# A change to a kernel

A Trainium2 kernel in Tile for eight cores. Each change is traced through the code before it is run; then its result is given, and at the end why.

## The inputs

From the reference program:

~~~python
D_MODEL = 1024
BATCH = 1
SEQ = 256
DEPTH = 1
GDN_HEADS = 8
GDN_DK = 128
GDN_DV = 128
GDN_CONV = 4
GDN_CHUNK = 64
NSA_HEADS = 8
NSA_GROUPS = 2
NSA_DH = 128
CMP_BLOCK = 32
CMP_STRIDE = 16
CMP_HIDDEN = 256
SEL_BLOCK = 64
SEL_TOPN = 16
WINDOW = 512
NSA_Q_BLOCK = 32
FORCE_BONUS = 1000.0
REL_BUCKETS = 32
REL_MAX_DIST = 1024
FFN_HIDDEN = ((8 * D_MODEL + 3 * 256 - 1) // (3 * 256)) * 256
NORM_EPS = 1e-6
GDN_QK_W = GDN_HEADS * GDN_DK
GDN_V_W = GDN_HEADS * GDN_DV
NSA_W = NSA_HEADS * NSA_DH
NSA_KV_W = NSA_GROUPS * NSA_DH
IN_SPLITS = (GDN_QK_W, GDN_QK_W, GDN_V_W, GDN_V_W, GDN_HEADS, GDN_HEADS,
             NSA_W, 6 * NSA_KV_W, 3 * NSA_HEADS, 2 * D_MODEL)
IN_WIDTH = sum(IN_SPLITS)
kernel_name = "hybrid_gdn_nsa_gated_merge_swiglu"
_drawn_inputs = setup_float32
def setup_float32(seed: int = 0) -> dict:
    key = jax.random.key(0)
    ks = jax.random.split(key, 21)
    L = DEPTH
    f32 = jnp.float32
    def nrm(k, shape, scale):
        return jax.random.normal(k, shape, f32) * scale
    dt = jnp.exp(jax.random.uniform(ks[5], (L, GDN_HEADS), f32, math.log(1e-3), math.log(1e-1)))
    return {
        "x": nrm(ks[0], (BATCH, SEQ, D_MODEL), 1.0),
        "norm1_w": 1.0 + nrm(ks[1], (L, D_MODEL), 0.02),
        "w_in": nrm(ks[2], (L, D_MODEL, IN_WIDTH), D_MODEL ** -0.5),
        "conv_w": nrm(ks[3], (L, GDN_CONV, 2 * GDN_QK_W + GDN_V_W), GDN_CONV ** -0.5),
        "a_log": jnp.log(jax.random.uniform(ks[4], (L, GDN_HEADS), f32, 1.0, 16.0)),
        "dt_bias": dt + jnp.log(-jnp.expm1(-dt)),
        "gdn_norm_w": 1.0 + nrm(ks[6], (L, GDN_DV), 0.02),
        "cmp_pe": nrm(ks[7], (L, 2, CMP_BLOCK, NSA_DH), 0.02),
        "cmp_w1": nrm(ks[8], (L, 2, CMP_BLOCK * NSA_DH, CMP_HIDDEN), (CMP_BLOCK * NSA_DH) ** -0.5),
        "cmp_w2": nrm(ks[9], (L, 2, CMP_HIDDEN, NSA_DH), CMP_HIDDEN ** -0.5),
        "q_norm_w": 1.0 + nrm(ks[10], (L, NSA_DH), 0.02),
        "k_norm_w": 1.0 + nrm(ks[11], (L, 3, NSA_DH), 0.02),
        "rel_bias": nrm(ks[12], (REL_BUCKETS, NSA_HEADS), 0.5),
        "w_proj_a": nrm(ks[13], (L, GDN_V_W, D_MODEL), GDN_V_W ** -0.5),
        "w_proj_b": nrm(ks[14], (L, NSA_W, D_MODEL), NSA_W ** -0.5),
        "w_out": nrm(ks[15], (L, D_MODEL, D_MODEL), D_MODEL ** -0.5),
        "norm2_w": 1.0 + nrm(ks[16], (L, D_MODEL), 0.02),
        "w_gate": nrm(ks[17], (L, D_MODEL, FFN_HIDDEN), D_MODEL ** -0.5),
        "w_up": nrm(ks[18], (L, D_MODEL, FFN_HIDDEN), D_MODEL ** -0.5),
        "w_down": nrm(ks[19], (L, FFN_HIDDEN, D_MODEL), FFN_HIDDEN ** -0.5),
    }
def setup_float32(seed=0):
    import zlib
    import numpy as np
    out = dict(_drawn_inputs(seed))
    spreads = {}
    factors = {'norm1_w': 4.28,
     'gdn_norm_w': 8.0,
     'cmp_pe': 43.521,
     'q_norm_w': 8.0,
     'k_norm_w': 8.0,
     'norm2_w': 13.517,
     'rel_bias': 4.98}
    for name, (base, spread) in spreads.items():
        noise = np.random.default_rng([zlib.crc32(name.encode()), seed]).standard_normal(out[name].shape)
        drawn = base * np.exp(spread * noise) if base else spread * noise
        out[name] = jnp.asarray(drawn.astype(out[name].dtype))
    for name, factor in factors.items():
        out[name] = (out[name] * factor).astype(out[name].dtype)
    return out
def setup_inputs():
    return {k: jnp.asarray(v).astype(jnp.bfloat16) for k, v in setup_float32(0).items()}
~~~

## The kernel

This version passes the check below. Parts that the changes do not touch are left out, as marked.

~~~python
import numpy as np
import ml_dtypes
import concourse.bass as bass
import concourse.tile as tile
from concourse import mybir
AF = mybir.ActivationFunctionType
OP = mybir.AluOpType
AX = mybir.AxisListType
F32 = mybir.dt.float32
BF = mybir.dt.bfloat16
NEG = -1e30
EPS = 1e-6
GROUPS = [list(range(8))]
BUCKET_EDGES = [16, 21, 27, 35, 46, 59, 77, 99, 128, 166, 216]
def input_shard_spec():
    ax = ("core_a", "core_b", "hbm")
    return {
        "a_log": (None, ax),
        "dt_bias": (None, ax),
        "rel_bias": (None, ax),
        "norm2_w": (None, ax),
        "cmp_pe": (None, "core_b", "hbm", None),
# ... lines 23 to 30 left out
class _InOrder:
    def __init__(self, tc, eng):
        self._tc, self._eng, self._last = tc, eng, None
    def pin(self, ins):
        if self._last is not None:
            self._tc.add_manual_dep(
                ins,
                self._last.name,
                mybir.DependencyInfo(mybir.DependencyClass.NoSync, mybir.DependencyReason.DATA),
                reason="program order",
            )
        self._last = ins
# ... lines 43 to 45 left out
            def index():
                block = self._tc.nc.cur_bb.bb.instructions
                seen = len(block)
                r = f()
                for ins in list(block)[seen:]:
                    self.pin(ins)
                return r
            return index
        def call(*a, **k):
            r = f(*a, **k)
            if r is not None and hasattr(r, "ins"):
                self.pin(r.ins)
            return r
        return call
def _consts():
# ... lines 61 to 66 left out
    def blk(n):
        return (i[:, None] // n) == (i[None] // n)
    m8 = blk(8)
    m32 = blk(32) & ~blk(8)
    m128 = ~blk(32)
    valid = np.zeros((128, 2))
    valid[:, 0] = i >= 31
    valid[:, 1] = 1
    mlo8 = np.where(m8 & (i[:, None] > i[None]), 0.0, NEG)
    big = np.concatenate([anti, upper, mask_lo, mask_up, mlo8, m32, m128, valid], 1)
    dist = 255 - np.arange(512)
    d = np.maximum(dist, 0)
# ... lines 79 to 82 left out
def kernel(tc, ins, outs):
    nc = tc.nc
    V, S, T, G, SY = (_InOrder(tc, e) for e in (nc.vector, nc.scalar, nc.tensor, nc.gpsimd, nc.sync))
# ... lines 86 to 93 left out
    ):
        def t_(shape, dt, name):
            return sb.tile(shape, dt, name=name)
        def pg(name, dt=F32, n=512):
            return ps.tile([128, n], dt, name=name, tag="g", bufs=4)
        def pn(name, dt=F32, n=512):
            return ps.tile([128, n], dt, name=name, tag="n", bufs=4)
        def send(cc, dst, src, recv, mode, pattern, sizes):
            inc = cc.remote_dma_broadcast_einops(dst, src, remote_sem=recv, sizes=sizes, **{mode: pattern})
            trig = next(i for i in reversed(nc.cur_bb.bb.instructions) if "RemoteDMABroadcast" in type(i).__name__ or "Broadcast" in type(i).__name__)
            G.pin(trig)
            return inc
        def exchange(name, dst, src, mode="repeat", pattern="R p f -> S p R f", sizes=None):
            with tc.collective(replica_groups=GROUPS, shared_outs=[dst], sems=1, stream=name) as cc:
                (recv,) = cc.sems
                inc = send(cc, dst, src, recv, mode, pattern, sizes)
                cc.wait_inc(recv, inc, acquire=[dst])
        def exchange2(name, pairs, pattern, sizes):
            dsts = [d for d, _ in pairs]
            with tc.collective(replica_groups=GROUPS, shared_outs=dsts, sems=1, stream=name) as cc:
                (recv,) = cc.sems
                inc = sum(send(cc, d, p, recv, "repeat", pattern, sizes) for d, p in pairs)
                cc.wait_inc(recv, inc, acquire=dsts)
        AGP = ("repeat", "R (q k) f -> S (R q) k f", {"k": 8})
# ... lines 118 to 139 left out
        gdram = nc.dram_tensor("gdram", [1, 512], BF)
        grow = t_([1, 512], BF, "grow")
        c1src = ins["cmp_w1"][0, 0].rearrange("(r p) c -> p r c", p=128)
        def wload(tile_ap, off, n=128):
            SY.dma_start(out=tile_ap, in_=w_in[0, :, bass.ds(off, n)].rearrange("(k p) c -> p k c", p=128))
        SY.dma_start(out=x[0][:], in_=ins["x"][0, 0:128, :])
        S.dma_start(out=x[1][:], in_=ins["x"][0, 128:256, :])
        S.dma_start(out=ident[:], in_=id_d[:])
        spid = SY.partition_id()
        S.dma_start(out=va[:], in_=ins["norm1_w"][:, :].rearrange("o (k p) -> (o k) p", p=128))
        S.preload_act_table_set("natural_log_exp_and_others")
        G.dma_start(out=hp2[:, 0:1], in_=ins["a_log"][:, :].to_broadcast([128, 1]))
        G.dma_start(out=hp2[:, 1:2], in_=ins["dt_bias"][:, :].to_broadcast([128, 1]))
# ... lines 153 to 155 left out
        SY.dma_start(
            out=vc_[:],
            in_=ins["conv_w"][0].rearrange("t (s c) -> t s c", s=3)[:, :, bass.ds(spid * 128, 128)],
        )
        SY.dma_start(out=cb[:], in_=big_d[:])
# ... lines 161 to 178 left out
        def loads_b():
            SY.dma_start(out=gdram[:, :], in_=grow[:])
            SY.dma_start(out=hk[:], in_=bass.AP(gdram[:, :].tensor, 0, [[1, 128], [1, 384]]))
        wz = t_([128, 512], BF, "wz")
        V.memset(wz[:], 0.0)
# ... lines 184 to 190 left out
        tpid = T.partition_id()
        gpid = G.partition_id()
        pads = []
        for nm_ in "kqv":
# ... lines 195 to 205 left out
        m128 = cb[:, 768:896]
        valid = cb[:, 896:898]
        def rsqrt(out_ap, in_ap, n):
            G.tensor_tensor(out=out_ap, in0=in_ap, in1=mhalf[0:in_ap.shape[0], 0:n], op=OP.pow)
        def warm(n):
            wp = pg("warm")
            for _ in range(n):
                T.matmul(wp[:], lhsT=wz[:, 0:128], rhs=wz[:], start=True, stop=True)
# ... lines 214 to 226 left out
        def xsl(k):
            b, i = slot[k]
            return xps[b][:, i * 256:(i + 1) * 256]
# ... lines 230 to 234 left out
        vx = t_([128, 2], F32, "vx")
        V.tensor_scalar(vx[:], ssx[:], 1.0 / 1024, EPS, OP.mult, OP.add)
        rsqrt(rstd[:], vx[:], 2)
        G.dma_start(out=vb[4:5, :], in_=ins["k_norm_w"][0, bass.ds((gpid % 4) // 2 + 1, 1), :])
        for k in (4, 5, 6):
            S.activation(hT[:, k, :], xsl(k), AF.Copy, scale=n1T[:, k:k + 1])
        for k in (0, 1, 2, 3):
            V.tensor_scalar(hT[:, k, :], xsl(k), n1T[:, k:k + 1], None, OP.mult)
# ... lines 243 to 252 left out
        for r in range(4, 8):
            S.activation(cdg[:, r, :], ident[:], AF.Copy, scale=cwT[:, r:r + 1])
        for r in range(0, 4):
            G.tensor_scalar(cdg[:, r, :], ident[:], cwT[:, r:r + 1], None, OP.mult)
# ... lines 257 to 260 left out
        for r in range(8, 12):
            G.tensor_scalar(cdg[:, r, :], ident[:], cwT[:, r:r + 1], None, OP.mult)
        G.tensor_copy(hTh[:], hT[:, :, bass.ds(gpid % 2 * 128, 128)])
        G.tensor_copy(rstdh[:], rstd[:, bass.ds(gpid % 2, 1)])
        xs = t_([128, 2, 128], BF, "xs")
        def proj(w, part=None, pp=None):
            pp = pn("pp") if pp is None else pp
            ks = korder if part is None else korder[4 * part:4 * part + 4]
            for k in ks:
                T.matmul(pp[:, 0:256], lhsT=w[:, k, :], rhs=hT[:, k, :], start=(k == korder[0]), stop=(k == korder[-1]))
            return pp if part == 0 else pp[:, 0:256]
# ... lines 272 to 282 left out
        za = t_([128, 2], F32, "za")
        V.tensor_scalar(za[:], abf[:, :, bass.ds(vpid, 1)].rearrange("p a o -> p (a o)"), hp2[:, 1:2], None, OP.add)
        nab = t_([128, 2], F32, "nab")
        V.scalar_tensor_tensor(nab[:], za[:], -1.0, za[:], OP.mult, OP.min)
# ... lines 287 to 298 left out
        def conv(pad, tap0):
            cp = pg("cp")
            for i in range(4):
                T.matmul(cp[:, 0:256], lhsT=cdg[:, tap0 + i, :], rhs=pad[:, i:i + 256], start=(i == 0), stop=(i == 3))
            return cp[:, 0:256]
        def silu2(cp, out_ap, nm):
            th = wk.tile([128, 256], F32, name="th" + nm, tag="th", bufs=3)
            S.activation(th[:], cp, AF.Tanh, scale=0.5)
            V.scalar_tensor_tensor(out_ap, th[:], 1.0, cp, OP.add, OP.mult)
        cpk = conv(pads[0], 4)
        ppq = proj(wq_, 1, ppq)
        sp = t_([128, 2], F32, "sp")
        V.scalar_tensor_tensor(sp[:], za[:], 0.0, lz[:], OP.max, OP.add)
        gd = t_([128, 2], F32, "gd")
        V.tensor_scalar(gd[:], sp[:], nega[:, 0:1], None, OP.mult)
# ... lines 314 to 316 left out
        gsel = t_([128, 2, 4], F32, "gsel")
        V.tensor_copy(gsel[:, :, 0:1], abf[:, :, bass.ds(vpid + 8, 1)])
        V.tensor_copy(gsel[:, :, 1:4], abf[:, :, bass.ds(vpid * 3 + 24, 3)])
        silu2(cpk, kqT[:, 0, :], "k")
        sqkq = t_([128, 2, 256], BF, "sqkq")
# ... lines 322 to 329 left out
        def masked(m):
            return m.unsqueeze(1).to_broadcast([128, 2, 128])
        dlo8 = t_([128, 2, 128], F32, "dlo8")
        V.tensor_tensor(dlo8[:], rwv, masked(mlo8), OP.add)
        V.tensor_tensor(pads[1][:, 3:259], ppq, rbc[:], OP.mult)
        kkp = pn("kkp")
# ... lines 336 to 341 left out
        sgt = t_([128, 2, 4], F32, "sgt")
        S.activation(sgt[:], gsel[:], AF.Tanh, scale=0.5)
        ppv = proj(wv_, None, pg("ppv"))
        cpq = conv(pads[1], 0)
        dlo = t_([128, 2, 128], F32, "dlo")
        dup = t_([128, 2, 128], F32, "dup")
        sg = t_([128, 2, 4], F32, "sg")
        ssk = t_([128, 2], F32, "ssk")
        rks = t_([128, 2], F32, "rks")
# ... lines 351 to 353 left out
        for c in range(2):
            S.activation(dlo8[:, c, :], dlo8[:, c, :], AF.Exp, bias=gc[:, c:c + 1])
        V.tensor_scalar(sg[:], sgt[:], 0.5, 0.5, OP.mult, OP.add)
        sgv = t_([128, 2], F32, "sgv")
        V.tensor_scalar(ssk[:], ssp[:, 0:2], 4 * EPS, None, OP.add)
        V.reciprocal(rks[:], ssk[:])
        V.tensor_tensor(arow[:], sg[:, :, 0], rks[:], OP.mult)
        rsqrt(rk[:], ssk[:], 2)
        Am = t_([128, 2, 128], BF, "Am")
# ... lines 363 to 365 left out
        NT = t_([128, 2, 128], BF, "NT")
# ... lines 367 to 369 left out
        thq = wk.tile([128, 256], F32, name="thq", tag="th", bufs=3)
        S.activation(thq[:], cpq, AF.Tanh, scale=0.5)
        for c in range(2):
            V.scalar_tensor_tensor(A8[:, c, :], kkv[:, c, 0, :], arow[:, c:c + 1], dlo8[:, c, :], OP.mult, OP.mult)
# ... lines 374 to 387 left out
        eq = t_([128, 2], F32, "eq")
        vec = t_([128, 21], F32, "vec")
        gw2 = t_([128, 1], F32, "gw2")
        zs = t_([128, 2, 128], F32, "zs")
        wpa = t_([128, 8, 128], BF, "wpa")
# ... lines 393 to 397 left out
        def gate(ap):
            G.memset(ap, 0.0)
        def loads_kv():
            gate(wmg[0:1, 0, 0, 0:1])
            wload(wmg[:, :, 0, :], spid * 128 + 6696)
        def loads_cmp():
            gate(wmg[0:1, 0, 1, 0:1])
            wload(wmg[:, :, 1, :], spid * 128 + 7720)
            SY.dma_start(out=wpb[:], in_=ins["w_proj_b"][0].rearrange("(p k) c -> p k c", k=8))
            SY.dma_start(out=wpa[:], in_=ins["w_proj_a"][0].rearrange("(p k) c -> p k c", k=8))
            SY.dma_start(out=wot[:], in_=ins["w_out"][0].rearrange("(p k) c -> p k c", k=8))
            SY.dma_start(out=wfg[:], in_=ins["w_gate"][0].rearrange("(k p) c -> p k c", p=128))
            SY.dma_start(out=wfu[:], in_=ins["w_up"][0].rearrange("(k p) c -> p k c", p=128))
            loads_down(0)
        def loads_down(m):
            mm = 128 if m < 2 else 96
            wd = ins["w_down"][0].rearrange("(r h) c -> h r c", h=352)
            if m > 0:
                gate(wfd[0:1, m, 0, 0:1])
            SY.dma_start(out=wfd[0:mm, m, :, :], in_=wd[m * 128:m * 128 + mm, :, :])
# ... lines 418 to 422 left out
        def ftile(n=128):
            ft[0] += 1
            return wk.tile([128, n], BF, name=f"f{ft[0]}", tag=f"f{n}", bufs=14)
        def cp_(c, out_ap, in_ap, scale=None):
            if c == 0:
                if scale is None:
                    V.tensor_copy(out_ap, in_ap)
                else:
                    V.tensor_scalar(out_ap, in_ap, scale, None, OP.mult)
            elif scale is None:
                S.copy(out_ap, in_ap)
            else:
                S.activation(out_ap, in_ap, AF.Copy, scale=scale)
        def gdn():
            N = [A8[:, c, :] for c in range(2)]
# ... lines 438 to 474 left out
            for c in range(2):
# ... lines 476 to 482 left out
                if c == 0:
                    G.tensor_tensor(brk[:], sg[:, :, 0], rk[:], OP.mult)
                    G.tensor_scalar(hbrk[:], brk[:], 0.5, None, OP.mult)
                yield
# ... lines 487 to 498 left out
            for c in range(2):
# ... lines 500 to 507 left out
                if c == 1:
                    tkp = pg("tkp", BF, 1024)
                    T.transpose(tkp[:, 0:128], kqT[:, 0, 0:128], ident[:])
                    for c in range(2):
                        T.transpose(tkp[:, (1 + c) * 128:(2 + c) * 128], v2T[:, c * 128:(c + 1) * 128], ident[:])
                    S.activation(rv[:, 0, :], tkp[:, 128:256], AF.Copy, scale=hbrk[:, 0:1])
                    S.activation(rv[:, 1, :], tkp[:, 256:384], AF.Copy, scale=hbrk[:, 1:2])
                    S.activation(kdec[:], tkp[:, 0:128], AF.Copy, scale=ekd[:, 0:1])
                yield
            p = pg("r7")
            xt = X2[0][:, 128:256]
            T.matmul(p[:, 0:128], lhsT=xt, rhs=A128[:, 0, :], start=True, stop=True)
            T.matmul(p[:, 128:256], lhsT=A128[:, 0, :], rhs=xt, start=True, stop=True)
            n0 = ftile(256)
            u0 = ftile(128)
            V.tensor_scalar(n0[:], p[:, 0:256], -1.0, None, OP.mult)
            pu = pg("r7u")
            T.matmul(pu[:, 0:128], lhsT=xt, rhs=rv[:, 0, :], start=True, stop=True)
            S.copy(u0[:], pu[:, 0:128])
            yield
            p1 = pg("r7b")
            xt1 = X2[1][:, 128:256]
            T.matmul(p1[:, 0:128], lhsT=xt1, rhs=A128[:, 1, :], start=True, stop=True)
            T.matmul(p1[:, 128:256], lhsT=A128[:, 1, :], rhs=xt1, start=True, stop=True)
            n1 = ftile(256)
            S.activation(n1[:], p1[:, 0:256], AF.Copy, scale=-1.0)
            yield
            p = pg("r8")
            T.matmul(p[:, 128:256], lhsT=n0[:, 0:128], rhs=n0[:, 128:256], start=True, stop=True)
            T.matmul(p[:, 0:128], lhsT=ident[:], rhs=u0[:], start=True, stop=False)
            T.matmul(p[:, 0:128], lhsT=n0[:, 128:256], rhs=u0[:], start=False, stop=True)
            w0 = ftile(256)
            V.tensor_copy(w0[:], p[:, 0:256])
            yield
            p1 = pg("r8b")
            T.matmul(p1[:, 256:384], lhsT=n1[:, 0:128], rhs=n1[:, 128:256], start=True, stop=True)
            T.matmul(p1[:, 0:256], lhsT=ident[:], rhs=X2[1][:], start=True, stop=False)
            T.matmul(p1[:, 0:128], lhsT=n1[:, 128:256], rhs=X2[1][:, 0:128], start=False, stop=False)
            T.matmul(p1[:, 128:256], lhsT=X2[1][:, 0:128], rhs=n1[:, 128:256], start=False, stop=True)
            yx = ftile(384)
            S.copy(yx[:], p1[:, 0:384])
            yield
            vn = t_([128, 2, 128], BF, "vn")
            p = pg("r9")
            T.matmul(p[:, 0:128], lhsT=ident[:], rhs=w0[:, 0:128], start=True, stop=False)
            T.matmul(p[:, 0:128], lhsT=w0[:, 128:256], rhs=w0[:, 0:128], start=False, stop=True)
            V.tensor_copy(vn[:, 0, :], p[:, 0:128])
            yield
            p1 = pg("r9b")
            T.matmul(p1[:, 0:128], lhsT=ident[:], rhs=yx[:, 128:256], start=True, stop=False)
            T.matmul(p1[:, 0:128], lhsT=yx[:, 0:128], rhs=yx[:, 256:384], start=False, stop=True)
            xt1 = ftile(128)
            S.copy(xt1[:], p1[:, 0:128])
            yield
            stp = pg("stp")
            T.matmul(stp[:, 0:128], lhsT=kdec[:], rhs=vn[:, 0, :], start=True, stop=True)
            st = t_([128, 128], BF, "st")
            V.tensor_copy(st[:], stp[:, 0:128])
            otp = pg("otp")
            T.matmul(otp[:, 0:128], lhsT=Pm[:, 0, :], rhs=vn[:, 0, :], start=True, stop=True)
            o0 = t_([128, 128], F32, "o0")
            S.copy(o0[:], otp[:, 0:128])
            yield
            sso = t_([128, 2], F32, "sso")
            vo = t_([128, 2], F32, "vo")
            ro = t_([128, 2], F32, "ro")
            qse = t_([128, 128], F32, "qse")
            def norm_out(c, o):
                j2 = wk.tile([128, 128], BF, name="junko", tag="junko")
                S.activation(j2[:], o, AF.Square, accum_out=sso[:, c:c + 1])
                G.tensor_scalar(vo[:, c:c + 1], sso[:, c:c + 1], 1.0 / 128, eq[:, c:c + 1], OP.mult, OP.add)
                rsqrt(ro[:, c:c + 1], vo[:, c:c + 1], 1)
            def finish_out(os):
                yv = [ftile(128) for _ in range(2)]
                for c in range(2):
                    V.scalar_tensor_tensor(yv[c][:], os[c][:], ro[:, c:c + 1], zs[:, c, :], OP.mult, OP.mult)
                for c in range(2):
                    ytp = pg("ytp", BF, 1024)
                    T.transpose(ytp[:, 0:128], yv[c][:], ident[:])
                    V.tensor_scalar(ya[c][:], ytp[:, 0:128], gw2[:, 0:1], None, OP.mult)
            ksp = pg("ksp")
            T.matmul(ksp[:, 0:128], lhsT=kqT[:, 0, 128:256], rhs=st[:], start=True, stop=True)
            w1 = t_([128, 128], BF, "w1")
            V.scalar_tensor_tensor(w1[:], ksp[:, 0:128], nsc1[:, 0:1], rv[:, 1, :], OP.mult, OP.add)
            qsp = pg("qsp")
            T.matmul(qsp[:, 0:128], lhsT=kqT[:, 1, 128:256], rhs=st[:], start=True, stop=True)
            yield
            S.activation(qse[:], qsp[:, 0:128], AF.Copy, scale=egc[:, 1:2])
            yield
            v1p = pg("v1p")
            T.matmul(v1p[:, 0:128], lhsT=xt1[:], rhs=w1[:], start=True, stop=True)
            V.tensor_copy(vn[:, 1, :], v1p[:, 0:128])
            yield
            o1p = pg("o1p")
            T.matmul(o1p[:, 0:128], lhsT=Pm[:, 1, :], rhs=vn[:, 1, :], start=True, stop=True)
            o1 = t_([128, 128], F32, "o1")
            V.tensor_tensor(o1[:], o1p[:, 0:128], qse[:], OP.add)
            yield
            norm_out(0, o0[:])
            norm_out(1, o1[:])
            yield
            finish_out((o0, o1))
            yield
        pT = t_([128, 8, 128], BF, "pT")
        mgp = []
        sgm = t_([128, 2, 256], F32, "sgm")
        def mgates2(b_):
            mr = wk.tile([128, 256], F32, name="mr", tag="mr")
            V.tensor_tensor(mr[:], mgp[b_][:, 0:256], rbc[:], OP.mult)
            mt = wk.tile([128, 256], F32, name="mt", tag="mt")
            S.activation(mt[:], mr[:], AF.Tanh, scale=0.5)
            G.tensor_scalar(sgm[:, b_, :], mt[:], 0.5, 0.5, OP.mult, OP.add)
        def nsa():
            kvp = pn("kvp")
            def kvmm(ks):
                for k in ks:
                    T.matmul(kvp[:, 0:256], lhsT=hTh[:, k, :], rhs=wkv[:, k, :, :].rearrange("p a c -> p (a c)"), start=(k == 0), stop=(k == 7))
            kvmm(range(2))
            V.tensor_tensor(pads[2][:, 3:259], ppv, rbc[:], OP.mult)
            V.tensor_tensor(dlo[:], rwv, masked(mlo), OP.add)
            yield
            kvmm(range(2, 8))
            ssn = t_([128, 1], F32, "ssn")
            j3 = wk.tile([128, 128], BF, name="junkk", tag="junko")
            S.activation(j3[:], kvp[:, 0:128], AF.Square, scale=rstdh[:, 0:1], accum_out=ssn[:])
            yield
            vk = t_([128, 1], F32, "vk")
            V.tensor_scalar(vk[:], ssn[:], 1.0 / 128, EPS, OP.mult, OP.add)
            V.scalar_tensor_tensor(dup[:], rwv, -1.0, masked(mup), OP.mult, OP.add)
            rkn = t_([128, 1], F32, "rkn")
            rsqrt(rkn[:], vk[:], 1)
            crp = proj(wcr, 0)
            for c in range(2):
                S.activation(dlo[:, c, :], dlo[:, c, :], AF.Exp, bias=gc[:, c:c + 1])
            for c in range(2):
                S.activation(dup[:, c, :], dup[:, c, :], AF.Exp, bias=ngc[:, c:c + 1])
            yield
            crp = proj(wcr, 1, crp)
            for c in range(2):
                V.scalar_tensor_tensor(Am[:, c, :], kkv[:, c, 0, :], arow[:, c:c + 1], dlo[:, c, :], OP.mult, OP.mult)
                G.tensor_tensor(A32[:, c, :], Am[:, c, :], m32, OP.mult)
            yield
            vbt = pn("vbt", BF, 1024)
            T.transpose(vbt[:, 0:21], vb[:], ident[0:21, 0:21])
            V.tensor_copy(vec[:], vbt[:, 0:21])
            kn = t_([128, 128], BF, "kn")
            V.tensor_scalar(kn[:], kvp[:, 0:128], rkn[:, 0:1], rstdh[:, 0:1], OP.mult, OP.mult)
            pay1 = t_([128, 256], BF, "pay1")
            S.activation(pay1[:, 128:256], kvp[:, 128:256], AF.Copy, scale=rstdh[:, 0:1])
            yield
            qp = pn("qp")
            def tokmm(p, w, a, ks):
                for k in ks:
                    T.matmul(p[:, a * 128:(a + 1) * 128], lhsT=hT[:, k, a * 128:(a + 1) * 128], rhs=w[:, k, :], start=(k == 0), stop=(k == 7))
            tokmm(qp, wnq, 0, range(8))
            craw = t_([128, 256], F32, "craw")
            V.tensor_tensor(craw[:], crp, rbc[:], OP.mult)
            knp = pn("knp", BF, 1024)
            T.transpose(knp[:, 0:128], kn[:], ident[:])
            yield
            tokmm(qp, wnq, 1, range(8))
            rpe = t_([128, 16, 16], BF, "rpe")
            V.tensor_tensor(rpe[:], craw[:].rearrange("p (n r) -> p r n", r=16), vec[:, 5:21].unsqueeze(2).to_broadcast([128, 16, 16]), OP.add)
            S.activation(pay1[:, 0:128], knp[:, 0:128], AF.Copy, scale=vec[:, 4:5])
            ev1 = t_([128, 8, 256], BF, "ev1")
            exchange("kv", ev1[:], pay1[:])
            loads_kv()
            ssqn = t_([128, 2], F32, "ssqn")
            for a_ in range(2):
                j4 = wk.tile([128, 128], BF, name="junkq", tag="junko")
                S.activation(j4[:], qp[:, a_ * 128:(a_ + 1) * 128], AF.Square, scale=rstd[:, a_:a_ + 1], accum_out=ssqn[:, a_:a_ + 1])
            yield
            cpv = conv(pads[2], 8)
            V.scalar_tensor_tensor(kqT[:, 1, :], thq[:], 1.0, cpq, OP.add, OP.mult)
            vq = t_([128, 2], F32, "vq")
            V.tensor_scalar(vq[:], ssqn[:], 1.0 / 128, EPS, OP.mult, OP.add)
            rq = t_([128, 2], F32, "rq")
            rsqrt(rq[:], vq[:], 2)
            yield
            cmpp = pn("cmpp")
            for j in range(2):
                for r in range(16):
                    T.matmul(cmpp[:, j * 16:(j + 1) * 16], lhsT=cw1[r // 8][:, r % 8, j * 128:(j + 1) * 128], rhs=rpe[:, r, :], start=(r == 0), stop=(r == 15))
            thv = wk.tile([128, 256], F32, name="thv", tag="th", bufs=3)
            S.activation(thv[:], cpv, AF.Tanh, scale=0.5)
            V.scalar_tensor_tensor(v2T[:], thv[:], 1.0, cpv, OP.add, OP.mult)
            sq_ = t_([128, 2], F32, "sq_")
            V.scalar_tensor_tensor(sq_[:], rq[:], 128 ** -0.5, rstd[:], OP.mult, OP.mult)
            yield
            pay2 = t_([128, 32], F32, "pay2")
            V.tensor_copy(pay2[:], cmpp[:, 0:32])
            ev2 = t_([128, 8, 32], F32, "ev2")
            exchange("cmp", ev2[:], pay2[:])
            loads_cmp()
            S.activation(ekd[:], gc[:, 0:1], AF.Exp, bias=gc[:, 2:3], scale=-1.0)
            S.activation(egc[:], gc[:, 0:2], AF.Exp)
            yield
            qn = t_([128, 2, 128], BF, "qn")
            for a in range(2):
                V.tensor_scalar(qn[:, a, :], qp[:, a * 128:(a + 1) * 128], sq_[:, a:a + 1], None, OP.mult)
            qtp = pn("qtp", BF, 1024)
            for a in range(2):
                T.transpose(qtp[:, a * 128:(a + 1) * 128], qn[:, a, :], ident[:])
            yield
            qT = t_([128, 256], BF, "qT")
            V.tensor_scalar(qT[:], qtp[:, 0:256], vec[:, 2:3], None, OP.mult)
            G.tensor_tensor(sqkq[:, 1, :], kqT[:, 1, :], kqT[:, 1, :], OP.mult)
            hid = t_([128, 2, 2, 15], F32, "hid")
            v4 = gpid // 4 * 4
            for v_ in range(2):
                h0 = ev2[:, bass.ds(v4 + 2 * v_, 1), :].rearrange("p o (j n) -> p (o j) n", n=16)
                h1 = ev2[:, bass.ds(v4 + 2 * v_ + 1, 1), :].rearrange("p o (j n) -> p (o j) n", n=16)
                G.tensor_tensor(hid[:, v_, :, :], h0[:, :, 0:15], h1[:, :, 1:16], OP.add)
            G.tensor_tensor(sgv[:], sg[:, :, 1], valid, OP.mult)
            G.tensor_scalar(gw2[:], vec[:, 0:1], 0.5, None, OP.mult)
            for a in range(2):
                G.tensor_copy(xs[:, a, :], x[a][:, bass.ds(gpid * 128, 128)])
            for c in range(2):
                T.matmul(kkv[:, c, 1, :], lhsT=kqT[:, 0, c * 128:(c + 1) * 128], rhs=kqT[:, 1, c * 128:(c + 1) * 128], start=True, stop=True)
            yield
            ssq_ = pn("ssq_")
            for c in range(2):
                T.matmul(ssq_[:, c:1 + c], lhsT=sqkq[:, 1, c * 128:(c + 1) * 128], rhs=ones1[:], start=True, stop=True)
            V.tensor_scalar(eq[:], ssq_[:, 0:2], 4 * EPS, EPS * 128, OP.add, OP.mult)
            V.scalar_tensor_tensor(nsc1[:], arow[:, 1:2], -1.0, egc[:, 1:2], OP.mult, OP.mult)
            yield
            t4 = tpid // 4 * 4
            def ev(w, half, kv):
                return ev1[:, bass.ds(t4 + 2 * w + half, 1), kv * 128:(kv + 1) * 128].rearrange("p o c -> p (o c)")
            l0 = pn("l0")
            for w in range(2):
                o = l0[:, w * 128:(w + 1) * 128]
                T.matmul(o, lhsT=anti, rhs=hk[:, 128:256], start=True, stop=False)
                T.matmul(o, lhsT=qT[:, 0:128], rhs=ev(w, 0, 0), start=False, stop=True)
            nm = t_([128, 2, 3], F32, "nm")
            V.tensor_reduce(out=nm[:, 0, 1:3], in_=l0[:, 0:256].rearrange("p (w s) -> p w s", w=2), axis=AX.X, op=OP.max, negate=True)
            thh = t_([128, 2, 2, 15], F32, "thh")
            S.activation(thh[:], hid[:], AF.Tanh, scale=0.5)
            hs = t_([128, 2, 2, 15], BF, "hs")
            V.scalar_tensor_tensor(hs[:].rearrange("p a b c -> p (a b c)"), thh[:].rearrange("p a b c -> p (a b c)"), 1.0, hid[:].rearrange("p a b c -> p (a b c)"), OP.add, OP.mult)
            V.tensor_tensor(Pm[:, 0, :], kkv[:, 0, 1, :], dup[:, 0, :], OP.mult)
            sums = t_([128, 2, 3], F32, "sums")
            pr0 = t_([128, 2, 128], BF, "pr0")
            pr1 = t_([128, 2, 256], BF, "pr1")
            prc = t_([128, 2, 15], BF, "prc")
            yield
            l1 = pn("l1")
            def l1mm(w):
                T.matmul(l1[:, w * 256:(w + 1) * 256], lhsT=anti, rhs=hk[:, 0:256], start=True, stop=False)
                for half in range(2):
                    T.matmul(l1[:, w * 256 + half * 128:w * 256 + (half + 1) * 128], lhsT=qT[:, 128:256], rhs=ev(w, half, 0), start=False, stop=(half == 1))
            def exp0(w):
                S.activation(pr0[:, w, :], l0[:, w * 128:(w + 1) * 128], AF.Exp, bias=nm[:, 0, 1 + w:2 + w], accum_out=sums[:, 0, 1 + w:2 + w])
            l1mm(0)
            kcp = pn("kcp")
            for v_ in range(2):
                for j in range(2):
                    T.matmul(kcp[0:15, v_ * 128:(v_ + 1) * 128], lhsT=hs[:, v_, j, :], rhs=cw2[:, v_, j, :], start=(j == 0), stop=(j == 1))
            l1mm(1)
            exp0(0)
            ssc = t_([15, 1], F32, "ssc")
            j5 = wk.tile([128, 128], BF, name="junkc", tag="junko")
            S.activation(j5[0:15, :], kcp[0:15, 0:128], AF.Square, scale=0.5, accum_out=ssc[:])
            exp0(1)
            vcn = t_([15, 1], F32, "vcn")
            V.tensor_scalar(vcn[:], ssc[:], 1.0 / 128, EPS, OP.mult, OP.add)
            rc = t_([15, 1], F32, "rc")
            rsqrt(rc[:], vcn[:], 1)
            V.tensor_reduce(out=nm[:, 1, 1:3], in_=l1[:, 0:512].rearrange("p (w s) -> p w s", w=2), axis=AX.X, op=OP.max, negate=True)
            V.tensor_tensor(Pm[:, 1, :], kkv[:, 1, 1, :], dup[:, 1, :], OP.mult)
            yield
            kcn = t_([15, 128], BF, "kcn")
            V.tensor_scalar(kcn[:], kcp[0:15, 0:128], rc[:, 0:1], 0.5, OP.mult, OP.mult)
            for w in range(2):
                S.activation(pr1[:, w, :], l1[:, w * 256:(w + 1) * 256], AF.Exp, bias=nm[:, 1, 1 + w:2 + w], accum_out=sums[:, 1, 1 + w:2 + w])
            vc = t_([15, 128], BF, "vc")
            S.activation(vc[:], kcp[0:15, 128:256], AF.Copy, scale=0.5)
            rsm = t_([128, 2, 3], F32, "rsm")
            cf = t_([128, 2, 3], F32, "cf")
            V.reciprocal(rsm[:, 0, 1:3], sums[:, 0, 1:3])
            V.tensor_tensor(cf[:, 0, 1:3], rsm[:, 0, 1:3], sg[:, 0, 2:4], OP.mult)
            for w in range(2):
                G.tensor_scalar(pr0[:, w, :], pr0[:, w, :], cf[:, 0, 1 + w:2 + w], None, OP.mult)
            yield
            kctp = pn("kctp", BF, 1024)
            T.transpose(kctp[:, 0:15], kcn[:], ident[0:15, 0:15])
            kcT = t_([128, 15], BF, "kcT")
            V.tensor_scalar(kcT[:], kctp[:, 0:15], vec[:, 3:4], None, OP.mult)
            yield
            lc = pn("lc")
            for a in range(2):
                o = lc[:, 16 * a:15 + 16 * a]
                b0 = 159 if a == 0 else 31
                T.matmul(o, lhsT=anti, rhs=hk[:, b0:b0 + 225:16], start=True, stop=False)
                T.matmul(o, lhsT=qT[:, a * 128:(a + 1) * 128], rhs=kcT[:], start=False, stop=True)
            zp = pn("zp")
            tokmm(zp, wgz, 0, range(8))
            V.tensor_reduce(out=nm[:, :, 0], in_=lc[:, 0:32].rearrange("p (w s) -> p w s", w=2)[:, :, 0:15], axis=AX.X, op=OP.max, negate=True)
            for a in range(2):
                S.activation(prc[:, a, :], lc[:, 16 * a:15 + 16 * a], AF.Exp, bias=nm[:, a, 0:1], accum_out=sums[:, a, 0:1])
            V.reciprocal(rsm[:, 1, 1:3], sums[:, 1, 1:3])
            V.tensor_tensor(cf[:, 1, 1:3], rsm[:, 1, 1:3], sg[:, 1, 2:4], OP.mult)
            for w in range(2):
                V.tensor_scalar(pr1[:, w, :], pr1[:, w, :], cf[:, 1, 1 + w:2 + w], None, OP.mult)
            yield
            ptp = pn("ptp", BF, 1024)
            for w in range(2):
                T.transpose(ptp[:, w * 128:(w + 1) * 128], pr0[:, w, :], ident[:])
            ptp2 = pn("ptp2", BF, 1024)
            for w in range(2):
                for s2 in range(2):
                    T.transpose(ptp2[:, (2 * w + s2) * 128:(2 * w + s2 + 1) * 128], pr1[:, w, s2 * 128:(s2 + 1) * 128], ident[:])
            tokmm(zp, wgz, 1, range(8))
            V.reciprocal(rsm[:, :, 0], sums[:, :, 0])
            V.tensor_tensor(cf[:, :, 0], rsm[:, :, 0], sgv[:], OP.mult)
            V.tensor_tensor(prc[:], prc[:], cf[:, :, 0:1].to_broadcast([128, 2, 15]), OP.mult)
            zr = t_([128, 2, 128], F32, "zr")
            thz = t_([128, 2, 128], F32, "thz")
            V.tensor_tensor(zr[:], zp[:, 0:256].rearrange("p (a c) -> p a c", a=2), rstd[:].unsqueeze(2).to_broadcast([128, 2, 128]), OP.mult)
            S.copy(pT[:, 0:2, :].rearrange("p a b -> p (a b)"), ptp[:, 0:256])
            S.activation(thz[:], zr[:], AF.Tanh, scale=0.5)
            yield
            S.copy(pT[:, 2:6, :].rearrange("p a b -> p (a b)"), ptp2[:, 0:512])
            V.scalar_tensor_tensor(zs[:].rearrange("p a c -> p (a c)"), thz[:].rearrange("p a c -> p (a c)"), 1.0, zr[:].rearrange("p a c -> p (a c)"), OP.add, OP.mult)
            yield
            ptc = pn("ptc", BF, 1024)
            for a in range(2):
                T.transpose(ptc[0:15, a * 128:(a + 1) * 128], prc[:, a, :], ident[:])
            V.tensor_copy(pT[0:15, 6:8, :].rearrange("p a b -> p (a b)"), ptc[0:15, 0:256])
            yield
            ybp = [pn("ybp") for _ in range(2)]
            for t in range(2):
                for w in range(2):
                    for s2 in range(1 + t):
                        T.matmul(ybp[t][:, 0:128], lhsT=ev(w, s2, 1), rhs=pT[:, 2 * t + (1 + t) * w + s2, :], start=(w == 0 and s2 == 0), stop=False)
            for t in range(2):
                T.matmul(ybp[t][:, 0:128], lhsT=vc[:], rhs=pT[0:15, 6 + t, :], start=False, stop=True)
            for t in range(2):
                S.copy(yb[:, t, :], ybp[t][:, 0:128])
            yield
        def gates():
            for b_ in range(2):
                mp = pg("mp")
                mgp.append(mp)
                for k in range(8):
                    T.matmul(mp[:, 0:256], lhsT=wmg[:, k, b_, :], rhs=hT[:, k, :], start=(k == 0), stop=(k == 7))
                    if k % 2 == 1:
                        yield
        steps = {"n": nsa(), "g": gdn(), "m": gates()}
        for step in "ng" * 8 + "gn" * 5 + "ngggg" + "ngmg" + "ngnggm" + "ngmgnm" + "nmnmnmg":
            next(steps[step], None)
        for c in range(2):
            exchange2(f"y{c}", [(evb[c][:], yb[:, c, :]), (eva[c][:], ya[c][:])], AGP[1], AGP[2])
        loads_down(2)
        for gen in steps.values():
            for _ in gen:
                pass
        for b_ in range(2):
            mgates2(b_)
        S.preload_act_table_set("silu_and_others")
        mx = [t_([128, 128], BF, f"mx{c}") for c in range(2)]
        evm = [t_([128, 8, 128], BF, f"evm{c}") for c in range(2)]
        h2 = [t_([128, 128], BF, f"h2{c}") for c in range(2)]
        evh = [t_([128, 8, 128], BF, f"evh{c}") for c in range(2)]
        x2b = [t_([128, 128], BF, f"x2b{c}") for c in range(2)]
        pay5 = [t_([128, 1], F32, f"pay5{c}") for c in range(2)]
        ev5 = [t_([128, 8, 1], F32, f"ev5{c}") for c in range(2)]
        r2 = [t_([128, 1], F32, f"r2{c}") for c in range(2)]
        act = [t_([128, 3, 128], BF, f"act{c}") for c in range(2)]
        eact = [[t_([128, 8, 128], BF, f"eact{c}{m}") for m in range(3)] for c in range(2)]
        x2t = [t_([128, 128], F32, f"x2t{c}") for c in range(2)]
        ob = [t_([128, 128], BF, f"ob{c}") for c in range(2)]
        evo = [t_([128, 8, 128], BF, f"evo{c}") for c in range(2)]
        tmb = [t_([128, 128], F32, f"tmb{c}") for c in range(2)]
        def mstage(t, b_):
            mp = pn("mstage")
            wt, ev = ((wpa, eva), (wpb, evb))[b_]
            for k in range(8):
                T.matmul(mp[:, 0:128], lhsT=wt[:, k, :], rhs=ev[t][:, k, :], start=(k == 0), stop=(k == 7))
            if b_ == 1:
                V.tensor_tensor(tmb[t][:], mp[:, 0:128], sgm[:, 1, t * 128:(t + 1) * 128], OP.mult)
                return
            tm = wk.tile([128, 128], F32, name="tm", tag="tm")
            V.tensor_tensor(tm[:], mp[:, 0:128], sgm[:, 0, t * 128:(t + 1) * 128], OP.mult)
            V.tensor_tensor(mx[t][:], tm[:], tmb[t][:], OP.add)
            exchange(f"mx{t}", evm[t][:], mx[t][:], *AGP)
        sq2 = [t_([128, 128], BF, f"sq2{c}") for c in range(2)]
        def xstage(t):
            xp_ = pg("x2p")
            T.matmul(xp_[:, 0:128], lhsT=xs[:, t, :], rhs=ident[:], start=True, stop=False)
            for k in range(8):
                T.matmul(xp_[:, 0:128], lhsT=wot[:, k, :], rhs=evm[t][:, k, :], start=False, stop=(k == 7))
            V.tensor_scalar(h2[t][:], xp_[:, 0:128], vec[:, 1:2], None, OP.mult)
            exchange(f"h2{t}", evh[t][:], h2[t][:])
            S.activation(sq2[t][:], xp_[:, 0:128], AF.Square)
            V.tensor_copy(x2b[t][:], xp_[:, 0:128])
        def sstage(t):
            sp_ = pn("sstage")
            T.matmul(sp_[:, 0:1], lhsT=sq2[t][:], rhs=ones1[:], start=True, stop=True)
            V.tensor_copy(pay5[t][:], sp_[:, 0:1])
            exchange(f"s2{t}", ev5[t][:], pay5[t][:])
        def tstage(t):
            xt_ = pg("x2tp")
            T.matmul(xt_[:, 0:128], lhsT=x2b[t][:], rhs=ident[:], start=True, stop=True)
            S.copy(x2t[t][:], xt_[:, 0:128])
        def rstage(t):
            s2t = wk.tile([128, 1], F32, name="s2t", tag="s2t")
            V.tensor_reduce(out=s2t[:], in_=ev5[t][:].rearrange("p r a -> p a r"), axis=AX.X, op=OP.add)
            v2_ = wk.tile([128, 1], F32, name="v2_", tag="v2_")
            V.tensor_scalar(v2_[:], s2t[:], 1.0 / 1024, EPS, OP.mult, OP.add)
            rsqrt(r2[t][:], v2_[:], 1)
        def fmm(t, m):
            mm = 128 if m < 2 else 96
            fp = pn("fp")
            for u, wt in enumerate((wfg, wfu)):
                for k in range(8):
                    T.matmul(fp[:, u * 128:u * 128 + mm], lhsT=evh[t][:, k, :], rhs=wt[:, k, m * 128:m * 128 + mm], start=(k == 0), stop=(k == 7))
            return fp
        def fact(t, m, fp):
            mm = 128 if m < 2 else 96
            sl = wk.tile([128, 128], F32, name="sl", tag="sl")
            S.activation(sl[:, 0:mm], fp[:, 0:mm], AF.Silu, scale=r2[t][:, 0:1])
            am = wk.tile([128, 128], BF, name="am", tag="am")
            V.tensor_tensor(am[:, 0:mm], sl[:, 0:mm], fp[:, 128:128 + mm], OP.mult)
            return am
        def fsend(t, m, am):
            mm = 128 if m < 2 else 96
            tp = pg("tp", BF, 1024)
            T.transpose(tp[0:mm, 0:128], am[:, 0:mm], ident[:])
            V.tensor_copy(act[t][0:mm, m, :], tp[0:mm, 0:128])
            exchange(f"act{t}{m}", eact[t][m][0:mm], act[t][0:mm, m, :])
        fo = [None, None]
        def dstage(t, m):
            mm = 128 if m < 2 else 96
            if m == 0:
                fo[t] = pg("fo")
            for r in range(8):
                T.matmul(fo[t][:, 0:128], lhsT=eact[t][m][0:mm, r, :], rhs=wfd[0:mm, m, r, :], start=(m == 0 and r == 0), stop=(m == 2 and r == 7))
        def ostage(t):
            V.scalar_tensor_tensor(ob[t][:], fo[t][:, 0:128], r2[t][:, 0:1], x2t[t][:], OP.mult, OP.add)
            exchange(f"out{t}", evo[t][:], ob[t][:])
            SY.dma_start(out=outs[0][0, t * 128:(t + 1) * 128, :], in_=evo[t][:].rearrange("p r c -> p (r c)"))
        warm(3)
        for t in range(2):
            for b_ in (1, 0):
                mstage(t, b_)
        warm(5)
        xstage(0)
        sstage(0)
        xstage(1)
        warm(2)
        loads_down(1)
        f00 = fmm(0, 0)
        rstage(0)
        sstage(1)
        f01 = fmm(0, 1)
        a00 = fact(0, 0, f00)
        fsend(0, 0, a00)
        rstage(1)
        f02 = fmm(0, 2)
        a01 = fact(0, 1, f01)
        fsend(0, 1, a01)
        f10 = fmm(1, 0)
        a02 = fact(0, 2, f02)
        fsend(0, 2, a02)
        f11 = fmm(1, 1)
        a10 = fact(1, 0, f10)
        fsend(1, 0, a10)
        f12 = fmm(1, 2)
        a11 = fact(1, 1, f11)
        fsend(1, 1, a11)
        dstage(0, 0)
        a12 = fact(1, 2, f12)
        fsend(1, 2, a12)
        tstage(0)
        tstage(1)
        dstage(0, 1)
        dstage(0, 2)
        ostage(0)
        dstage(1, 0)
        dstage(1, 1)
        dstage(1, 2)
        ostage(1)
~~~

## The check

Each version is built for the chip and then run in the instruction-level simulator with its race detector on. The run must end, and the outputs must be finite and agree with the reference within bounds. A version can fail by a data race, a semaphore race, a deadlock, NaN or inf, wrong values, a read of memory that it has not written, or a refusal by the build. The simulator fills memory that was never written with NaN and refuses most reads of bytes that still belong to an earlier tile. Tile gives a tile its slot at its first write; tiles of one tag take their slots in the order in which the code first writes them, while other ready work may be reordered; a deadlock over slots is found when the kernel is built.

## Change 1, to the kernel above

~~~diff
--- before.py
+++ after.py
@@ -712,16 +712,16 @@
             qT = t_([128, 256], BF, "qT")
             V.tensor_scalar(qT[:], qtp[:, 0:256], vec[:, 2:3], None, OP.mult)
             G.tensor_tensor(sqkq[:, 1, :], kqT[:, 1, :], kqT[:, 1, :], OP.mult)
+            G.tensor_tensor(sgv[:], sg[:, :, 1], valid, OP.mult)
+            G.tensor_scalar(gw2[:], vec[:, 0:1], 0.5, None, OP.mult)
+            for a in range(2):
+                G.tensor_copy(xs[:, a, :], x[a][:, bass.ds(gpid * 128, 128)])
             hid = t_([128, 2, 2, 15], F32, "hid")
             v4 = gpid // 4 * 4
             for v_ in range(2):
                 h0 = ev2[:, bass.ds(v4 + 2 * v_, 1), :].rearrange("p o (j n) -> p (o j) n", n=16)
                 h1 = ev2[:, bass.ds(v4 + 2 * v_ + 1, 1), :].rearrange("p o (j n) -> p (o j) n", n=16)
                 G.tensor_tensor(hid[:, v_, :, :], h0[:, :, 0:15], h1[:, :, 1:16], OP.add)
-            G.tensor_tensor(sgv[:], sg[:, :, 1], valid, OP.mult)
-            G.tensor_scalar(gw2[:], vec[:, 0:1], 0.5, None, OP.mult)
-            for a in range(2):
-                G.tensor_copy(xs[:, a, :], x[a][:, bass.ds(gpid * 128, 128)])
             for c in range(2):
                 T.matmul(kkv[:, c, 1, :], lhsT=kqT[:, 0, c * 128:(c + 1) * 128], rhs=kqT[:, 1, c * 128:(c + 1) * 128], start=True, stop=True)
             yield
@@ -741,10 +741,6 @@
                 T.matmul(o, lhsT=qT[:, 0:128], rhs=ev(w, 0, 0), start=False, stop=True)
             nm = t_([128, 2, 3], F32, "nm")
             V.tensor_reduce(out=nm[:, 0, 1:3], in_=l0[:, 0:256].rearrange("p (w s) -> p w s", w=2), axis=AX.X, op=OP.max, negate=True)
-            thh = t_([128, 2, 2, 15], F32, "thh")
-            S.activation(thh[:], hid[:], AF.Tanh, scale=0.5)
-            hs = t_([128, 2, 2, 15], BF, "hs")
-            V.scalar_tensor_tensor(hs[:].rearrange("p a b c -> p (a b c)"), thh[:].rearrange("p a b c -> p (a b c)"), 1.0, hid[:].rearrange("p a b c -> p (a b c)"), OP.add, OP.mult)
             V.tensor_tensor(Pm[:, 0, :], kkv[:, 0, 1, :], dup[:, 0, :], OP.mult)
             sums = t_([128, 2, 3], F32, "sums")
             pr0 = t_([128, 2, 128], BF, "pr0")
@@ -758,6 +754,10 @@
                     T.matmul(l1[:, w * 256 + half * 128:w * 256 + (half + 1) * 128], lhsT=qT[:, 128:256], rhs=ev(w, half, 0), start=False, stop=(half == 1))
             def exp0(w):
                 S.activation(pr0[:, w, :], l0[:, w * 128:(w + 1) * 128], AF.Exp, bias=nm[:, 0, 1 + w:2 + w], accum_out=sums[:, 0, 1 + w:2 + w])
+            thh = t_([128, 2, 2, 15], F32, "thh")
+            S.activation(thh[:], hid[:], AF.Tanh, scale=0.5)
+            hs = t_([128, 2, 2, 15], BF, "hs")
+            V.scalar_tensor_tensor(hs[:].rearrange("p a b c -> p (a b c)"), thh[:].rearrange("p a b c -> p (a b c)"), 1.0, hid[:].rearrange("p a b c -> p (a b c)"), OP.add, OP.mult)
             l1mm(0)
             kcp = pn("kcp")
             for v_ in range(2):
@@ -854,7 +854,7 @@
                     if k % 2 == 1:
                         yield
         steps = {"n": nsa(), "g": gdn(), "m": gates()}
-        for step in "ng" * 8 + "gn" * 5 + "ngggg" + "ngmg" + "ngnggm" + "ngmgnm" + "nmnmnmg":
+        for step in "ng" * 8 + "gngnggngngngg" + "gngmg" + "ngnggm" + "ngmgnm" + "nmnmnmg":
             next(steps[step], None)
         for c in range(2):
             exchange2(f"y{c}", [(evb[c][:], yb[:, c, :]), (eva[c][:], ya[c][:])], AGP[1], AGP[2])
~~~

### Trace

1. Hunks in order.
 - Hunk 1: on the gpsimd queue, `sgv`, `gw2` and the two `xs` copies move ahead of the `hid` adds. Besides these, tiles `sg`, `cb` (through `valid`), `vec`, `x`, `ev2`, `hid`; no PSUM.
 - Hunk 2: removes `thh`/`hs` from the segment that holds `l0`.
 - Hunk 3: puts those same four lines at the head of the next segment, before `l1mm(0)`.
 - Hunk 4: the driver string. `"gn" * 5 + "ngggg" + "ngmg"` becomes `"gngnggngngngg" + "gngmg"`; the tail is unchanged.

2. Hunk 1: are the moved operands written earlier in the code? `sg` comes from `V.tensor_scalar(sg[:], sgt[:], 0.5, 0.5, ...)`, before any generator. `vec` comes from `V.tensor_copy(vec[:], vbt[:, 0:21])` in the fifth nsa segment. `x` is loaded at the start. The operands are all SBUF views, so gpsimd may take them. `hid` still follows `exchange("cmp", ...)`, whose `cc.wait_inc(recv, inc, acquire=[dst])` covers `ev2`. `xs` is now copied before that wait matters, and `x` is not overwritten in the printed lines. Closed.

3. Hunks 2 and 3: who reads `hs` first? The `kcp` matmuls, `lhsT=hs[:, v_, j, :]`, which stand after `l1mm(0)` and so after the moved lines. `hid` is written two segments before. On ScalarE the Tanh now stands just before `exp0(0)`; on VectorE the `hs` product stands after `Pm[:, 0, :]`. Neither neighbour needs the other. Shapes are unchanged: [128, 2, 2, 15], flattened to 60. Closed.

4. Hunk 4, counting g. Old: 8 + 5 + 4 + 2 + 3 + 2 + 1 = 25. New: `gngnggngngngg` has 8 and `gngmg` has 3, so 8 + 8 + 3 + 3 + 2 + 1 = 25. The m count is 7 in both; `gates()` has 2 × 4 = 8 yields, and its last piece falls to the drain loop before `mgates2`. No difference there.

5. Counting n. Old: 8 + 5 + 1 + 1, then `ngnggm` 2, `ngmgnm` 2, `nmnmnmg` 3, total 22. New: `gngnggngngngg` has n at places 2, 4, 7, 9, 11, that is 5; `gngmg` has 1; the tail has 7. Total 8 + 5 + 1 + 7 = 21. One nsa step is gone.

6. Does nsa need 22? Its segments end after: 1 `dlo` add, 2 `ssn`, 3 `dup` exp, 4 `A32`, 5 `pay1` right half, 6 `knp`, 7 `ssqn`, 8 `rq`, 9 `sq_`, 10 `egc`, 11 `qtp`, 12 `kkv`, 13 `nsc1`, 14 `prc` declared, 15 `Pm` 1, 16 `pr0` scaled, 17 `kcT`, 18 `pr1` scaled, 19 `thz`, 20 `zs`, 21 `pT[0:15, 6:8]`, 22 `yb`. So 21 calls stop at the yield before `ybp = [pn("ybp") ...]`. `S.copy(yb[:, t, :], ybp[t][:, 0:128])` has not been issued when the string ends.

7. What comes next in the code? `exchange2(f"y{c}", [(evb[c][:], yb[:, c, :]), (eva[c][:], ya[c][:])], ...)` for c = 0 and 1, and only after `loads_down(2)` the drain `for _ in gen: pass`. So both sends take `yb` as source first, and segment 22 is traced afterwards. Tile derives read-after-write edges from the order of the code. Here the send is the earlier access, so the later copies become writes after a read, and nothing makes the send wait for them. No other write of `yb` is printed. Its declaration lies in left-out lines, and nothing printed suggests an initial fill.

8. The remaining crossings between generators. Taking gdn as 25 segments, with 13 from `r7` on, `r7` is g13 and the `otp` step is g19. The new order is g9 n9 g10 n10 g11 g12 n11 g13 n12 g14 n13 g15 g16 g17 n14 g18 m g19 n15 g20 n16 g21 g22 m n17 g23. `v2T` (n9) and `ekd` (n10) precede g12; `Pm` 0 (n14) precedes g19; `nsc1` (n13) precedes g20; `Pm` 1 (n15) precedes g23; `zs` (n20) precedes g25. These hold. The early gdn lines are partly left out, so that numbering rests on the passing count.

9. Weighing. Hunks 1 to 3 are harmless. The certain fault is the dropped n: on every schedule the y exchange sends `yb` from bytes that no instruction has written. The first manifestation should be that read being refused as uninitialised. A refusal of the slotless tile at build is a lesser possibility. The forecast is failure by a read of unwritten memory.

Verdict before the run: it reads memory that it has not written, or goes out of bounds (chance of passing: 3 in 100).

### Result

The version read memory that it had not written, or went out of bounds.

~~~text
concourse.bass_interp.WorkerFailure: Worker process crashed during simulation: 1 (exit code 1), 3 (exit code 1), 5 (exit code 1), 6 (exit code 1), 8 (exit code 1)
Worker 1 raised RuntimeError: Attempt to read data for sbuf tensor yb_422 (id: 107) accessed memory that's uninitialized
(The other workers' errors are in this exception's `raised`, and on stderr.)
~~~

## Trying a fix

Steps 5 to 7 found this fault: with 21 `n` calls, both `y` sends precede `S.copy(yb[:, t, :], ...)`. Worker 1 names that source, `yb_422` (id 107), as uninitialized. The repair supplies the missing `n` before `gngmg`, restoring the passing kernel's counts before the unchanged tail.

~~~diff
--- before.py
+++ after.py
@@ -855,5 +855,5 @@
                         yield
         steps = {"n": nsa(), "g": gdn(), "m": gates()}
-        for step in "ng" * 8 + "gngnggngngngg" + "gngmg" + "ngnggm" + "ngmgnm" + "nmnmnmg":
+        for step in "ng" * 8 + "gngnggngngngg" + "ngngmg" + "ngnggm" + "ngmgnm" + "nmnmnmg":
             next(steps[step], None)
         for c in range(2):
~~~

The string now has 22 `n`, 25 `g` and 7 `m`, so segment 22 writes both halves of `yb` before the sends. From `g17` on the order of steps equals the passing kernel's, and `Pm`, `nsc1` and `zs` still precede their readers. No tile is added, and the new crossings between `g9` and `g16` keep `v2T` and `ekd` before `g12`. The remaining risk is a left-out early line of `gdn()`, which is small. Chance of passing: 92 in 100.

The patched version passed the check.

The run confirms that a 22nd `n` before the sends cures the fault; it was not run on a chip. All four hunks stay, hunk 4 with one letter more. No run tested hunks 1 to 3 alone. Draining `steps["n"]` before the `exchange2` loop would be another place to mend it. The forecast's weighing of the early `gdn()` lines rested on left-out code.

## Why change 1 failed

The rule is the code's: a generator segment exists for the scheduler only once `next` has run it, and dependencies follow the order in which segments are traced. A send traced before the write of its source never waits for it. Before the change the string held as many letters n as `nsa()` has segments. A chip would be harmed (not run): the peers would receive bytes that are not this core's result, and `mstage` multiplies them by `wpb`.

The trace in hindsight. The cause was the right one. Steps 5 to 7 decided it, and they hold: the count of n, the count of segments, and the sends traced before the drain.

Step 3 is false in "`hid` is written two segments before": after the move `hid` is in segment 12 and `hs` in segment 15, so three; two was the old distance. The closure stands.

Step 7 rested on the left-out declaration of `yb`; the message settles that at least some of the bytes read from it had never been written, so no earlier fill covered them. Step 8 rested on left-out early lines of `gdn()` for its 25 segments; the patched version's pass supports its outcome for the patched order, not the numbering. Step 9 kept a build refusal open; the run reached simulation, which settles it.

To carry over. When a change edits the string that steps interleaved generators, count each letter against that generator's yields, and check that the segment writing a buffer is stepped before any code, in another generator or outside the loop, that sends or otherwise reads it.
